# A change to a kernel

A Trainium2 kernel in raw Bass. Each change is traced through the code before it is run; then its result is given, and at the end why.

## The inputs

From the reference program:

~~~python
D_MODEL = 1024
BATCH = 1
SEQ = 256
DEPTH = 1
HEAD_DIM = 64
NSA_HEADS = 8
NSA_GROUPS = 2
NSA_REP = NSA_HEADS // NSA_GROUPS
CMP_BLOCK = 32
CMP_STRIDE = 16
CMP_HIDDEN = 256
SEL_BLOCK = 64
SEL_TOPK = 16
NSA_WINDOW = 512
NSA_QBLOCK = 128
SWA_HEADS = 8
SWA_KV_HEADS = 2
SWA_REP = SWA_HEADS // SWA_KV_HEADS
SWA_WINDOW = 128
SWA_QBLOCK = 128
D_FF = 4 * D_MODEL
NUM_BUCKETS = 32
MAX_DISTANCE = 1024
N_BIAS_HEADS = NSA_HEADS + SWA_HEADS
RMS_EPS = 1e-6
NSA_Q_DIM = NSA_HEADS * HEAD_DIM
NSA_KV_DIM = NSA_GROUPS * HEAD_DIM
SWA_Q_DIM = SWA_HEADS * HEAD_DIM
SWA_KV_DIM = SWA_KV_HEADS * HEAD_DIM
IN_SIZES = (NSA_Q_DIM,) + (NSA_KV_DIM,) * 6 + (3 * NSA_HEADS, SWA_Q_DIM, SWA_KV_DIM, SWA_KV_DIM, D_MODEL, D_MODEL)
IN_DIM = int(sum(IN_SIZES))
IN_OFFSETS = tuple(int(o) for o in np.cumsum(IN_SIZES)[:-1])
EPS = 1e-6
POOL_WINDOWS = (2, 4, 8, 16)
POOL_GROUPS = 4
POOL_WIDTH = D_MODEL // 2
POOL_GROUP_DIM = POOL_WIDTH // POOL_GROUPS
DN_HEADS = 8
CONV_WIDTH = 4
def setup_inputs(seed=0):
    out = dict(first_inputs(seed))
    for name, value in second_inputs(seed + 1).items():
        if name != "x":
            out[name + "_2"] = value
    return out
def setup_inputs(seed=0):
    import zlib
    import numpy as np
    out = dict(_drawn_inputs(seed))
    spreads = {}
    factors = {'attn_sinks': 6.288, 'dn_norm_w_2': 4.043, 'ffn_norm_w_2': 2.957}
    for name, (base, spread) in spreads.items():
        noise = np.random.default_rng([zlib.crc32(name.encode()), seed]).standard_normal(out[name].shape)
        drawn = base * np.exp(spread * noise) if base else spread * noise
        out[name] = jnp.asarray(drawn.astype(out[name].dtype))
    for name, factor in factors.items():
        out[name] = (out[name] * factor).astype(out[name].dtype)
    return out
~~~

## The kernel

This version passes the check below. Parts that the changes do not touch are left out, as marked.

~~~python
import math
import numpy as np
import concourse.bass as bass
from concourse import mybir
from concourse.alu_op_type import AluOpType as ALU
F32 = mybir.dt.float32
F32R = mybir.dt.float32r
U32 = mybir.dt.uint32
ACT = mybir.ActivationFunctionType
AX = mybir.AxisListType.X
P = 128
SEQ = 256
TT = SEQ // P
D = 1024
KC = D // P
HEADS = 8
HD = 64
CMP_BLOCK, CMP_STRIDE = 32, 16
N_CMP = (SEQ - CMP_BLOCK) // CMP_STRIDE + 1
# ... lines 20 to 24 left out
CONV_TAPS = 4
# ... lines 26 to 37 left out
CONST = {}
# ... lines 39 to 47 left out
PARAM = {}
for _name, _n in (("g_mix", KC), ("g_mlp", KC), ("g_mix2", KC), ("pool_scale", 4), ("conv_w", 24 * CONV_TAPS),
# ... lines 50 to 56 left out
SPLIT_SLABS = ((0, "q_nsa", "features"), (1, "k_att", "features"), (2, "v_att", "rows"), (3, "q_swa", "features"),
               (4, "gate_a0", "features"), (5, "gate_a1", "features"), (6, "cmp_kv", "features"), (9, "gate_b0", "features"),
               (10, "gate_b1", "features"), (13, "w_out", "rows"), (14, "w_out", "rows")) \
    + tuple((15 + s, f"mlp_in{s}", "features") for s in range(8)) + tuple((23 + s, "mlp_out", "rows") for s in range(8)) \
    + tuple((31 + s, f"qkv{s}", "features") for s in range(6))
OUT_HALF = 18
MLP_HALF = OUT_HALF + 4
# ... lines 64 to 70 stand in the diff
def t5_bucket_bounds():
    first = list(range(16))
    for b in range(16, 32):
        first.append(math.ceil(16 * 64 ** ((b - 16) / 16) - 1e-6))
    return first
def shape_constants():
    out = np.zeros((P, N_CONST), np.float32)
    def put(name, a):
        lo, n = CONST[name]
        out[:, lo:lo + n] = np.asarray(a, np.float32).reshape(-1, n)
# ... lines 81 to 110 left out
def build(nc, x, consts, params, gains, weights, keys_in, experts, out):
# ... lines 112 to 120 left out
    h_tok = sb("residual", [P, TT, D])
    uT = sb("normed_T", [P, KC, SEQ])
    gain_bc = sb("gain_rows", [P, 2, D])
    stat = sb("norm_stats", [P, 3, 8, 16])
    WORK = 30240
    work = sb("work", [P, WORK])
    small = sb("small", [P, 384])
    psum = nc.alloc_psum_tensor("psum", [P, 8, 512], F32)
    bias_dram = nc.dram_tensor("bias_rows_dram", [2, HEADS, BIAS_ROW], F32)
    def C(name):
        lo, n = CONST[name]
        return cst[:, lo:lo + n]
    def PR(name):
        lo, n = PARAM[name]
        return par[:, lo:lo + n]
    def view(tensor, lo, *dims):
        n = int(np.prod(dims))
        names = [f"d{i}" for i in range(len(dims))]
        v = tensor[:, lo:lo + n]
        if len(dims) == 1:
            return v
        return v.rearrange(f"p ({' '.join(names)}) -> p {' '.join(names)}",
                           **{a: s for a, s in zip(names[1:], dims[1:])})
    def bc(ap, shape, axis):
        return ap.unsqueeze(axis).to_broadcast(shape)
# ... lines 146 to 152 left out
    u_hi = split_part("mlp_in_hi", "normed_T", 0, [P, KC, SEQ])
    u_lo = split_part("mlp_in_lo", "work", 16384, [P, KC, SEQ])
    mixed_hi = split_part("mixed_hi", "work", 6144, [P, KC, SEQ])
    mixed_lo = split_part("mixed_lo", "work", 22528, [P, KC, SEQ])
# ... lines 157 to 183 left out
    X = view(work, 0, UNITS, P)
# ... lines 185 to 211 left out
    wT_q = [view(work, lo, HEADS, 4, CHUNK) for lo in (16480, 2048)]
    dn_T = z_T
    dn_up_at = (8288, 26208, None, 20576)
    u2_hi = split_part("mixer_in_hi", "work", 18528, [P, KC, SEQ])
# ... lines 216 to 222 stand in the diff
    keys = view(work, 14432, 16, N_KEYS)
    dot_junk = view(work, 16480, D)
    result = xn
    routing = 17504
    mixer_constants = CONST["ones"][0]
    slots = [view(work, lo, 2 * D) for lo in (20480, 22528, 24576, 26624, 4096, 10240, 8192)] \
        + [cst[:, mixer_constants:mixer_constants + 2 * D], view(work, 12288, 2 * D)] \
        + [ring[:, r, half * 2 * D:(half + 1) * 2 * D] for r in (0, 1, 2) for half in range(2)] \
        + [uT[:, :, :].rearrange("p k n -> p (k n)"), view(work, 2048, 2 * D), view(work, 14432, 2 * D)]
# ... lines 232 to 238 left out
        earlier = [k for k in range(m) if expert_slot[k] == s]
# ... lines 240 to 288 left out
    def S(name):
        if name not in sems:
            sems[name] = nc.alloc_semaphore(name)
        return sems[name]
    bank_full = [nc.alloc_semaphore(f"bank{b}_full") for b in range(8)]
    bank_free = [nc.alloc_semaphore(f"bank{b}_free") for b in range(8)]
    slab_in = [nc.alloc_semaphore(f"slab{r}_loaded") for r in range(RING)]
    slot_in = [nc.alloc_semaphore(f"expert_slot{s}_loaded") for s in range(len(slots))]
    filled = {}
    fills = [0] * 8
    slab_last = []
    def full(eng, name, bank=0):
        b, n = filled[name, bank]
        eng.wait_ge(bank_full[b], n)
        return psum[:, b, :]
    def freeing(eng):
        def free(ins, name, bank=0):
            b, n = filled[name, bank]
            ins.then_inc(bank_free[b], 1)
            eng.wait_ge(bank_free[b], n)
        return free
    signalled = {}
    def landed(eng, name):
        signalled[name] = signalled.get(name, 0) + 1
        eng.wait_ge(S(name), signalled[name])
# ... lines 314 to 321 stand in the diff
        return 2 * (n // 4) + n % 2, n % 4 // 2
    ATT = ((0, 1), (1, 1), (2, 1), (0, 0), (1, 0), (2, 0))
    def groups(n):
        return ((0, 4), (4, 8), (8, 12), (12, 16)) if n < UNITS - 1 else ((0, 4), (4, 8), (8, 12), (12, 14), (14, 16))
# ... lines 326 to 347 left out
    def half_views(h):
        n, name, cut = SPLIT_SLABS[h // 2]
        kcs = 4 if name == "mlp_out" else KC
        hi = w_hi[HI_PLACES[h]][:, :].rearrange("p (k n) -> p k n", k=KC if cut == "features" else kcs // 2)
        loaded, low = (t[:, n % RING, :].rearrange("p (k n) -> p k n", k=kcs) for t in (ring, w_lo))
        if cut == "features":
            part = slice((h % 2) * 256, (h % 2) * 256 + 256)
            return loaded[:, :, part], low[:, :, part], hi
        part = slice((h % 2) * kcs // 2, (h % 2 + 1) * kcs // 2)
        return loaded[:, part, :], low[:, part, :], hi
    def half_read(eng, h):
        n, name, cut = SPLIT_SLABS[h // 2]
        if name == "mlp_out":
            eng.wait_ge(S("mlp_out_half_read"), h - HIDDEN_HALF + 1)
# ... lines 362 to 366 left out
    with block as block:
        @block.tensor
        def _(pe):
# ... lines 370 to 372 left out
            def open_bank(name, i=0):
                while next_bank[0] in held_banks:
                    next_bank[0] = (next_bank[0] + 1) % 8
                b = next_bank[0]
                next_bank[0] = (b + 1) % 8
                if fills[b]:
                    pe.wait_ge(bank_free[b], fills[b])
                fills[b] += 1
                filled[name, i] = (b, fills[b])
                return psum[:, b, :]
            def close_bank(ins, name, i=0):
                ins.then_inc(bank_full[filled[name, i][0]], 1)
# ... lines 385 to 389 left out
            def slab_read(name, i=0):
                slab_last.append(filled[name, i])
            def mm(o, l, r, start=True, stop=True):
                return nc.tensor.matmul(o, l, r, start=start, stop=stop)
            ident = C("ident")
            def transposes(name, src, n_banks=4, norm=None, scale=None):
                banks = [open_bank(name, i) for i in range(n_banks)]
                for t in range(TT):
                    if norm is not None:
                        pe.wait_ge(S("normed_ready"), TT * norm + t + 1)
                    for i in range(n_banks):
                        for a in range(2):
                            c = 2 * i + a
                            o, rows = banks[i][:, a * SEQ + t * P:a * SEQ + (t + 1) * P], src[:, t, c * P:(c + 1) * P]
# ... lines 404 to 409 stand in the diff
                for i in range(n_banks):
                    ps = open_bank(name, i)
                    for a in range(min(2, groups - 2 * i)):
                        f = (2 * i + a) * P
                        for k in range(kcs):
                            if after and i == a == 0 and k % 2 == 0:
                                drained(pe, after, k // 2)
                            ins = mm(ps[:, a * SEQ:(a + 1) * SEQ], w[:, k, f:f + P], moving[:, k, :], k == 0, k == kcs - 1)
# ... lines 418 to 420 left out
                slab_read(name, n_banks - 1)
            split_n = [0]
            def take_half():
                h = split_n[0]
                split_n[0] += 1
                if h % 2 == 0:
                    assert slab_n[0] == SPLIT_SLABS[h // 2][0]
                    slab_n[0] += 1
                if h in DVE_HALVES:
                    pe.wait_ge(S("vector_weight_lo_ready"), DVE_HALVES.index(h) + 1)
                else:
                    pe.wait_ge(S("weight_lo_ready"), h + 1 - sum(g < h for g in DVE_HALVES))
                _, lo, hi = half_views(h)
                return hi, lo
# ... lines 435 to 438 left out
            def split_features(name, groups=4, after=None, src=(u_hi, u_lo), between={}):
                for i in range(2):
                    if 2 * i in between:
                        between[2 * i]()
                    hi, lo = take_half()
                    ps = open_bank(name, i)
                    for a in range(min(2, groups - 2 * i)):
                        if a and 2 * i + a in between:
                            between[2 * i + a]()
                        f = slice(a * P, (a + 1) * P)
                        for k in range(KC):
                            if after and i == a == 0 and k % 2 == 0:
                                drained(pe, after, k // 2)
                            ins = three(ps[:, a * SEQ:(a + 1) * SEQ], hi[:, k, f], lo[:, k, f], src[0][:, k, :], src[1][:, k, :],
# ... lines 453 to 465 stand in the diff
                            ins = three(banks[t][:, 0:width], src_hi[:, c, tok], src_lo[:, c, tok], hi[:, k, 0:width], lo[:, k, 0:width],
                                        c == 0, c == KC - 1)
                        if part:
                            close_bank(ins, name, bank + t)
                slab_read(name, bank + 1)
            pe.wait_ge(S("constants_loaded"), 16)
            transposes("mix_T", normed, norm=0)
            split_features("q_nsa", after="mix_T")
# ... lines 474 to 476 left out
            for table in range(2):
                ps = open_bank("bias", table)
                close_bank(mm(ps[0:HEADS, 0:BIAS_ROW], PR("rel_bias")[0:33, table * HEADS:(table + 1) * HEADS], buckets[0:33, table, :]),
# ... lines 480 to 482 left out
            def att_scores(n):
                br, t = ATT[n]
                width = (t + 1) * P
# ... lines 486 to 603 left out
            def up_proj(name, src, kcs, between={}):
                w = take_slab().rearrange("p (k n) -> p k n", k=kcs)
                for i in range(4):
                    ps = open_bank(name, i)
                    for a in range(2):
# ... lines 609 to 611 left out
                        for k in range(kcs):
                            ins = mm(ps[:, a * SEQ:(a + 1) * SEQ], w[:, k, f:f + P], src[:, k, :], k == 0, k == kcs - 1)
                    close_bank(ins, name, i)
                slab_read(name, 3)
            up_proj("up_swa", o_swa_T, 4, {1: compressed_probs_T, 3: compressed_out, 7: o_nsa_transposes})
            for i in range(2):
# ... lines 618 to 634 stand in the diff
                        for half in range(2):
                            b = filled["mlp_out", 2 * t + half][0]
                            cols = slice(half * 512, (half + 1) * 512)
                            ins = three(psum[:, b, :], hidden_hi[:, f, tok], hidden_lo[:, f, tok], hi[:, k, cols], lo[:, k, cols],
# ... lines 639 to 651 stand in the diff
                for t in range(TT):
                    for a in range(4):
                        cols = slice(8 * t + 2 * a, 8 * t + 2 * a + 2)
                        if s < 2:
                            ins = mm(ps[:, cols], square_buf[:, s % 2, a, t * P:(t + 1) * P], C("ones")[:, 0:2])
                        else:
                            for c in range(2):
                                tokens = slice(t * P + c * CHUNK, t * P + (c + 1) * CHUNK)
# ... lines 660 to 666 stand in the diff
                    for t in range(TT):
                        for k in range(KC):
                            ins = mm(ps[:, t * 16:(t + 1) * 16], uT[:, k, t * P:(t + 1) * P], w[:, k, :], k == 0, k == KC - 1)
                    close_bank(ins, "beta_a")
                if s >= 2:
                    square_sums(s - 2)
            feature_major("xa", uT, KC)
            pe.wait_ge(S("g_ready"), 1)
            ps = open_bank("g_sums")
            for t in range(TT):
                mm(ps[:, t * 8:(t + 1) * 8], C("tri"), g_log[:, t, :])
            for t in range(TT):
                ins = mm(ps[:, 16 + t * 8:16 + (t + 1) * 8], C("chunk_ones"), g_log[:, t, :])
# ... lines 680 to 833 left out
            def expert_in_T(t):
                pe.wait_ge(S("normed_ready"), TT * 3 + t + 1)
# ... lines 836 to 935 left out
        def _(dve):
# ... lines 937 to 939 left out
            def settle(ins):
                chained[0] += 1
                ins.then_inc(S("vector_chain"), 1)
                dve.wait_ge(S("vector_chain"), chained[0])
# ... lines 944 to 950 left out
            def scaled(n, t, src, dst, gain=None, sem="normed_ready"):
                r = stat[:, 2, n, t:t + 1]
                if gain is None:
                    ins = V.tensor_scalar(dst[:, t, :], src[:, t, :], r, None, ALU.mult)
                else:
                    ins = V.scalar_tensor_tensor(out=dst[:, t, :], in0=src[:, t, :], scalar=r, in1=gain, op0=ALU.mult, op1=ALU.mult)
                ins.then_inc(S(sem), 1)
                landed(dve, sem)
            def scale_diagonal(n, t, dst):
                rstd_done(dve, n, t)
                V.tensor_scalar(dst[:, t, :], C("ident"), stat[:, 2, n, t:t + 1], None, ALU.mult).then_inc(S("normed_ready"), 1)
                landed(dve, "normed_ready")
# ... lines 963 to 969 stand in the diff
                for half in range(2):
# ... lines 971 to 986 stand in the diff
            mean_squares(0, h_tok, range(TT), work[:, 4096:4096 + D])
            rstd_done(dve, 0)
            for t in range(TT):
                scaled(0, t, h_tok, normed)
            dve.wait_ge(S("parameters_loaded"), 16)
            g_mix = PR("g_mix")
            for i in range(4):
                ps = full(dve, "mix_T", i)
                for a in range(2):
                    c = 2 * i + a
                    last = V.tensor_scalar(u_hi[:, c, :], ps[:, a * SEQ:(a + 1) * SEQ], g_mix[:, c:c + 1], None, ALU.mult)
                settle(last)
                for a in range(2):
                    c = 2 * i + a
                    last = V.scalar_tensor_tensor(out=u_lo[:, c, :], in0=ps[:, a * SEQ:(a + 1) * SEQ], scalar=g_mix[:, c:c + 1],
                                                  in1=u_hi[:, c, :].bitcast(F32), op0=ALU.mult, op1=ALU.subtract)
                free(last, "mix_T", i)
            def vector_weight_low(h):
                dve.wait_ge(S("weight_hi_ready"), h + 1)
                loaded, low, high = half_views(h)
                V.tensor_tensor(low, loaded, high.bitcast(F32), ALU.subtract).then_inc(S("vector_weight_lo_ready"), 1)
                landed(dve, "vector_weight_lo_ready")
            vector_weight_low(DVE_HALVES[0])
            def att_softmax(n):
                br, t = ATT[n]
                width = (t + 1) * P
# ... lines 1013 to 1038 left out
            def att_combine(n):
# ... lines 1040 to 1042 left out
                dst = o_swa[:, t, :] if br == 2 else (o_nsa[:, t, :] if br == 0 else o_tmp)
# ... lines 1044 to 1048 left out
            def drain_cmp_in():
                for kv in range(2):
                    ps = full(dve, "cmp_kv", kv).rearrange("p (g m c l) -> p g m c l", g=2, c=8, l=2)
                    for lp in range(2):
                        rows = slice(lp * HD, (lp + 1) * HD)
                        for a in range(2):
                            for g in range(2):
                                dst = cmp_in[rows, kv, a * 8:(a + 1) * 8, g * 16:g * 16 + N_CMP]
                                last = V.tensor_copy(dst, ps[rows, g, a:a + N_CMP, :, lp].transpose([0, 2, 1]))
                    free(last, "cmp_kv", kv)
                    V.tensor_copy(cmp_in[:, kv, :, 15], PR("pos_k" if kv == 0 else "pos_v")).then_inc(S("cmp_in_ready"), 1)
# ... lines 1060 to 1070 left out
            for kv in range(2):
                drained(dve, "cmp_hid", kv)
                dve.wait_ge(S("cmp_act_zero"), 1)
                for jh in range(2):
                    hv = cmp_hid[:, kv, jh, :].rearrange("p (g n) -> p g n", g=2)
                    av = cmp_act[:, kv, jh, :].rearrange("p (g n) -> p g n", g=2)
                    last = V.tensor_scalar(av[:, :, 0:N_CMP], hv[:, :, 0:N_CMP], cmp_hid[:, kv, jh, 15:16], None, ALU.add)
                last.then_inc(S("cmp_pre_ready"), 1)
# ... lines 1079 to 1082 left out
            for jh in range(2):
                for g in range(2):
                    last = V.tensor_copy(cmp_rep[:, jh, g * 4:(g + 1) * 4, :],
                                         bc(cmp_act[:, 1, jh, g * 16:(g + 1) * 16], [P, 4, 16], 1))
            last.then_inc(S("cmp_rep_ready"), 1)
# ... lines 1088 to 1103 left out
            V.tensor_tensor(sv, sv, bc(cmp_max, [P, TT, HEADS, 16], 3), ALU.subtract).then_inc(S("cmp_shifted_ready"), 1)
# ... lines 1105 to 1128 left out
            for i in range(4):
# ... lines 1130 to 1133 left out
                settle(V.tensor_tensor(mixed_T[:, c, :], mixed_T[:, c, :], gate_a[:, c, :], ALU.add))
                settle(V.tensor_copy(mixed_hi[:, c, :], mixed_T[:, c, :]))
                V.tensor_tensor(mixed_lo[:, c, :], mixed_T[:, c, :], mixed_hi[:, c, :].bitcast(F32), ALU.subtract).then_inc(S("mixed_ready"), 1)
                landed(dve, "mixed_ready")
# ... lines 1138 to 1149 stand in the diff
                    drained(dve, f"mlp_in{s}", i)
                    hid = hidden[:, f:f + 2, :]
                    settle(V.tensor_tensor(hid, hid, hid, ALU.mult))
                    settle(V.tensor_copy(hidden_hi[:, f:f + 2, :], hid))
# ... lines 1154 to 1176 stand in the diff
                    c = 4 * s + 2 * i
                    dve.wait_ge(S("qkv_copied"), 2 * s + i + 1)
                    ps = full(dve, f"qkv{s}", i)
                    for a in range(2):
                        last = V.tensor_scalar(post[:, c + a, :], ps[:, a * SEQ:(a + 1) * SEQ], cw[:, c + a, CONV_TAPS - 1:CONV_TAPS], None, ALU.mult)
                    free(last, f"qkv{s}", i)
                    drained(dve, f"qkv{s}", i)
                for j in range(CONV_TAPS - 1):
                    for a in range(4):
                        c = 4 * s + a
                        last = V.scalar_tensor_tensor(out=post[:, c, :], in0=pre[:, c, j:j + SEQ], scalar=cw[:, c, j:j + 1],
                                                      in1=post[:, c, :], op0=ALU.mult, op1=ALU.add)
                    if j < CONV_TAPS - 2:
                        settle(last)
                last.then_inc(S("conv_ready"), 1)
# ... lines 1192 to 1232 left out
            V.tensor_tensor(win_b[:, :, 16:272], win_b[:, :, 16:272], xa[:, :, 16:272], ALU.subtract).then_inc(S("pooled_ready"), 1)
# ... lines 1234 to 1239 left out
            V.tensor_tensor(k_dec, g_last, g_cum, ALU.subtract).then_inc(S("k_dec_log_ready"), 1)
# ... lines 1241 to 1256 left out
            for G in range(4):
# ... lines 1258 to 1261 left out
                for a in range(4):
                    last = V.scalar_tensor_tensor(out=Dm[:, 4 * G + a, :], in0=ps[:, a, :], scalar=beta_r2[:, t, h0 + a:h0 + a + 1],
# ... lines 1264 to 1301 left out
            for c in range(N_CHUNKS):
                t, r = c // 2, (c % 2) * CHUNK
                rows = slice(r, r + CHUNK)
                for hg in range(2):
                    u = slice(t * HEADS + hg * 4, t * HEADS + hg * 4 + 4)
                    if c > 0:
                        ps = full(dve, f"o{c}", hg).rearrange("p (a n) -> p a n", a=4)
                        V.tensor_tensor(v_tok[rows, u, :], v_tok[rows, u, :], ps[rows, :, :], ALU.subtract).then_inc(S("new_values_ready"), 1)
                        landed(dve, "new_values_ready")
                if c < N_CHUNKS - 1:
                    for hg in range(2):
                        hs = slice(hg * 4, hg * 4 + 4)
                        ps = full(dve, f"kv{c}", hg).rearrange("p (a n) -> p a n", a=4)
                        if c == 0:
                            last = V.tensor_copy(state[:, hs, :], ps)
                            free(last, f"kv{c}", hg)
                        else:
                            for a in range(4):
                                h = hg * 4 + a
                                last = V.scalar_tensor_tensor(out=state[:, h, :], in0=state[:, h, :],
# ... lines 1322 to 1351 left out
            for t in range(TT):
                u = slice(t * HEADS, (t + 1) * HEADS)
                V.tensor_tensor(o_tok[:, u, :], o_tok[:, u, :], bc(stat[:, 2, 5, u], [P, HEADS, P], 2), ALU.mult).then_inc(S("o_normed_ready"), 1)
# ... lines 1355 to 1357 left out
            def gate_outputs(t):
                for i in range(2):
                    ps = full(dve, "dn_T", 2 * t + i).rearrange("p (a c n) -> p a c n", a=4, c=2)
                    z = z_T[:, 4 * i:4 * i + 4, t * P:(t + 1) * P].rearrange("p a (c n) -> p a c n", c=2)
                    for c in range(2):
                        last = V.scalar_tensor_tensor(out=z[:, :, c, :], in0=ps[:, :, 1 - c, :], scalar=PR("dn_norm"), in1=z[:, :, c, :],
# ... lines 1364 to 1371 left out
            def add_dn(j, t):
                f, tok = slice(2 * j, 2 * j + 2), slice(t * P, (t + 1) * P)
# ... lines 1374 to 1376 left out
                V.tensor_tensor(mixed2_T[:, f, tok], mixed2_T[:, f, tok], gate_b2[:, f, tok], ALU.add).then_inc(S("mixed2_ready"), 1)
# ... lines 1378 to 1380 left out
            def add_mixer(t, half):
# ... lines 1382 to 1386 left out
                if half:
                    ins.then_inc(S("normed_ready"), 1)
# ... lines 1389 to 1398 left out
            def route(n, stage):
# ... lines 1400 to 1423 left out
                elif stage == 6:
# ... lines 1425 to 1427 left out
                    for h in range(2):
                        last = V.tensor_tensor(hot[:, h, :, :], bc(pos_f[:, h, :], [P, 16, 16], 2), bc(C("iota"), [P, 16, 16], 1), ALU.is_equal)
                    chain(last)
                else:
                    for h in range(2):
                        last = V.tensor_tensor(hot[:, h, :, :], hot[:, h, :, :], bc(top_f[:, h, :], [P, 16, 16], 1), ALU.mult)
# ... lines 1434 to 1455 left out
            def add_experts(t):
                dve.wait_ge(S("up_used"), (UNITS - 2 * (TT - 1 - t)) * TOPK)
                for half in range(2):
                    cols = slice(half * 512, (half + 1) * 512)
                    last = V.tensor_tensor(h_tok[:, t, cols], psum[:, filled["y", 2 * t + half][0], :], h_tok[:, t, cols], ALU.add)
# ... lines 1461 to 1499 left out
        def _(act):
            free = freeing(act)
            A = nc.scalar
            def copy(out_, in_, scale=1.0):
                return A.activation(out_, in_, ACT.Copy, scale=scale)
# ... lines 1505 to 1507 left out
            def weight_high(h):
                n = SPLIT_SLABS[h // 2][0]
                before = [g for g in range(h) if HI_PLACES[g] == HI_PLACES[h]]
                if before:
                    half_read(act, before[-1])
# ... lines 1513 to 1525 stand in the diff
            full(act, "mix_T", 3)
            weight_high(2)
            scale = float(HD) ** -0.5
            for i in range(2):
                ps = full(act, "q_nsa", i)
                free(copy(q_nsa[:, 2 * i:2 * i + 2, :].rearrange("p a n -> p (a n)"), ps, scale), "q_nsa", i)
                weight_high(3 + i)
            for table in range(2):
                ps = full(act, "bias", table)
                free(copy(bias_rows[0:HEADS, table, :], ps[0:HEADS, 0:BIAS_ROW]), "bias", table)
# ... lines 1536 to 1555 left out
            def att_exp(n):
                br, t = ATT[n]
                width = (t + 1) * P
# ... lines 1559 to 1561 left out
                for h in range(HEADS):
                    s = scores[:, h * width:(h + 1) * width]
                    last = A.activation(s, s, ACT.Exp, bias=neg_max[:, h:h + 1], accum_out=denom[:, h:h + 1])
                last.then_inc(S("probs_ready"), 1)
# ... lines 1566 to 1570 left out
            def drain_gate(name, dst, s, banks=range(2), func=ACT.Sigmoid):
# ... lines 1572 to 1623 left out
            free(copy(cmp_pT.rearrange("p t n -> p (t n)"), ps[:, 0:256]), "cmp_pT")
            weight_high(18)
            weight_high(19)
            for i in range(2):
                ps = full(act, "o_nsa_T", i)
                free(copy(o_nsa_T[:, 2 * i:2 * i + 2, :].rearrange("p a n -> p (a n)"), ps), "o_nsa_T", i)
            weight_high(20)
            weight_high(21)
            act.wait_ge(S("mixed_ready"), 4)
            weight_high(22)
            weight_high(23)
            def squares(n, part, src):
# ... lines 1636 to 1666 stand in the diff
                    c = 4 * s + 2 * i
                    copy(pre[:, c:c + 2, 3:3 + SEQ], ps.rearrange("p (a n) -> p a n", a=2)).then_inc(S("qkv_copied"), 1)
                    if s < 4 or (s, i) == (4, 0):
                        weight_high(QKV_HALF + 3 + 2 * s + i)
# ... lines 1671 to 1746 left out
            for c in range(N_CHUNKS):
# ... lines 1748 to 1754 left out
                for hg in range(2):
                    u = slice(t * HEADS + hg * 4, t * HEADS + hg * 4 + 4)
                    dst = X if c else o_tok
# ... lines 1758 to 1760 left out
            def mixer_squares(t, half):
                drained(act, "mix_out", half * TT + t)
                A.activation(work[:, 29280:29792], h_tok[:, t, half * 512:(half + 1) * 512], ACT.Square, scale=D ** -0.5,
                             accum_out=stat[:, 0, 6, 2 * t + half:2 * t + half + 1]).then_inc(S("norm_squares"), 1)
# ... lines 1765 to 1792 left out
            def gelu(n, k):
                par, (lo, hi) = n % UNIT_BUFS, groups(n)[k]
                act.wait_ge(S("dots_done"), n * TOPK + hi)
                A.activation(acts[:, par, lo:hi], dots[:, par, lo:hi], ACT.Gelu, scale=token_scale(n)).then_inc(S("gelu_ready"), 1)
            def diagonals(n, k):
                par = n % UNIT_BUFS
                act.wait_ge(S("coef_ready"), group_number(n, k) + 1)
                for i in range(*groups(n)[k]):
# ... lines 1801 to 1803 left out
                    A.activation(diags[:, m % DIAGS, :], C("ident"), ACT.Copy, scale=coef[:, par, i:i + 1]).then_inc(S("diag_ready"), 1)
# ... lines 1805 to 1842 left out
        def _(pool):
            free = freeing(pool)
            G_ = nc.gpsimd
            def rstd(n, t=None, width=TT):
                cols = slice(0, width) if t is None else slice(t, t + 1)
                if (n, t) in SQUARES:
                    pool.wait_ge(S("norm_squares"), SQUARES[n, t])
                    sums = stat[:, 0, n, :]
                    mean = sums[:, cols]
                    if n in (1, 3, 6):
                        mean = stat[:, 1, n, 2 + t:3 + t]
                        G_.tensor_tensor(mean, sums[:, 2 * t:2 * t + 1], sums[:, 2 * t + 1:2 * t + 2], ALU.add).then_inc(S("mean_parts"), 1)
                        landed(pool, "mean_parts")
                    G_.tensor_tensor(stat[:, 1, n, cols], mean, C("eps"), ALU.add).then_inc(S("mean_parts"), 1)
                    landed(pool, "mean_parts")
                else:
                    variances[0] += 1
                    pool.wait_ge(S("variance_ready"), variances[0])
                G_.tensor_tensor(stat[:, 2, n, cols], stat[:, 1, n, cols], C("neg_half")[:, 0:cols.stop - cols.start], ALU.pow)\
                    .then_inc(S("rstd_ready"), 1)
                landed(pool, "rstd_ready")
            variances = [0]
            pool.wait_ge(S("constants_loaded"), 16)
            def weight_low(h):
                pool.wait_ge(S("weight_hi_ready"), h + 1)
                loaded, low, high = half_views(h)
                G_.tensor_tensor(low, loaded, high.bitcast(F32), ALU.subtract).then_inc(S("weight_lo_ready"), 1)
                landed(pool, "weight_lo_ready")
            rstd(0)
            for h in range(OUT_HALF + 2):
# ... lines 1873 to 1889 stand in the diff
                drained(pool, f"ssq{2 * kind}")
                G_.tensor_tensor(kq_norms[:, kind, :, :].rearrange("p t h -> p (t h)"), kq_squares[:, kind, :, :].rearrange("p t h -> p (t h)"),
                                 C("neg_half"), ALU.pow).then_inc(S("kq_norms_ready"), 1)
                landed(pool, "kq_norms_ready")
            for G in range(4):
# ... lines 1895 to 1897 left out
                G_.tensor_tensor(Dm[:, u, :], Dm[:, u, :], bc(C("strict_neg"), [P, 4, P], 1), ALU.mult)
                G_.tensor_tensor(DTm[:, u, :], DTm[:, u, :], bc(C("tri"), [P, 4, P], 1), ALU.mult).then_inc(S("masked_decay_ready"), 1)
# ... lines 1900 to 1956 left out
        def _(sp):
            sp.dma_start(h_tok[:, :, :], x.rearrange("(t p) d -> p t d", p=P)).then_inc(S("x_loaded"), 16)
# ... lines 1959 to 1961 left out
            for n in range(N_SLABS):
# ... lines 1963 to 1975 left out
                if n >= RING:
                    b, v = slab_last[slab_before(n)]
                    if b == "mlp":
                        sp.wait_ge(S("mlp_out_half_read"), v)
# ... lines 1980 to 1988 left out
                if n == 3:
                    sp.dma_start(gain_bc[:, :, :], gains[0:2].unsqueeze(0).to_broadcast([P, 2, D])).then_inc(S("gains_loaded"), 16)
                if n == 40:
                    drained(sp, "mlp_out", 3)
                    sp.dma_start(gain_bc[:, :, :], gains[2:4].unsqueeze(0).to_broadcast([P, 2, D])).then_inc(S("gains_loaded"), 16)
# ... lines 1994 to 1997 left out
def lay_out(a):
# ... lines 1999 to 2032 left out
    def put(name, v):
        lo, n = PARAM[name]
# ... lines 2035 to 2071 left out
~~~

## The check

Each version is built for the chip and then run in the instruction-level simulator with its race detector on. The run must end, and the outputs must be finite and agree with the reference within bounds. A version can fail by a data race, a semaphore race, a deadlock, NaN or inf, wrong values, a read of memory that it has not written, or a refusal by the build. The simulator fills memory that was never written with NaN and refuses most reads of bytes that still belong to an earlier tile. The race detector takes semaphore waits and drains, with what follows from them, as order. Queue order serves between TensorE's matmuls and transposes, except in the row-tile case below; on another engine it does not order a compute instruction's write after an earlier compute instruction's read, whatever the distance. It also counts as data races, when nothing orders them, two engines on one PSUM bank and 32-partition quadrant, reads included; two matmuls from different row tiles of one tiling mode into one bank and quadrant; and two Pool instructions in which different Q7 cores both read or both write the same 16 partitions, the cores being counted from each operand's start partition. A wait on an engine's compute instruction covers its earlier compute instructions. Most reads of SBUF or PSUM bytes last written under another tensor's name are refused, padding included.

## Change 1, to the kernel above

~~~diff
--- before.py
+++ after.py
@@ -64,7 +64,7 @@
 HIDDEN_HALF = MLP_HALF + 16
 QKV_HALF = HIDDEN_HALF + 16
 SPLIT_HALVES = 2 * len(SPLIT_SLABS)
-DVE_HALVES = (5, QKV_HALF + 1)
+DVE_HALVES = (5, MLP_HALF + 1, QKV_HALF + 1)
 HI_PLACES = [(22528, 24576, 26624)[h % 3] for h in range(OUT_HALF)] + [0, 2048, 4096, 8192] \
     + [(18432, 20480, 22528)[h % 3] for h in range(QKV_HALF - MLP_HALF)] \
     + [(26624, 22528, 24576)[h % 3] for h in range(SPLIT_HALVES - QKV_HALF)]
@@ -216,7 +216,7 @@
     u2_lo = split_part("mixer_in_lo", "work", 16480, [P, KC, SEQ])
     mixed2_T = view(work, 12384, KC, SEQ)
     mlp_scale = view(work, 26624, TT, P)
-    mixer_scale = view(work, 12384, TT, P)
+    mixer_scale = view(work, 29712, TT, P)
     xn = view(work, 0, TT, D)
     q_peer = view(work, 2048, 2, 4, SEQ)
     key_scores = view(work, 6144, 8, 2, N_KEYS)
@@ -314,8 +314,9 @@
     def drained(eng, name, bank=0):
         b, n = filled[name, bank]
         eng.wait_ge(bank_free[b], n)
-    RSTDS = [(0, None), (1, 0), (1, 1), (2, 0), (2, 1), (3, 0), (3, 1), (4, 0), (4, 1), (5, None), (6, 0), (6, 1), (7, 0), (7, 1)]
-    SQUARES = {(1, 0): 3, (1, 1): 4, (2, 0): 5, (2, 1): 6, (3, 0): 8, (3, 1): 10, (4, 0): 11, (4, 1): 12, (6, 0): 14, (6, 1): 16}
+    RSTDS = [(0, None), (1, 0), (2, 0), (1, 1), (2, 1), (3, 0), (4, 0), (3, 1), (4, 1), (5, None), (6, 0), (6, 1), (7, 0), (7, 1)]
+    BANK_SQUARES = {"w_out": (1, 2, 3, 5), "mlp_out": (7, 8, 10, 11)}
+    SQUARES = {(1, 0): 3, (2, 0): 4, (1, 1): 5, (2, 1): 6, (3, 0): 8, (4, 0): 9, (3, 1): 11, (4, 1): 12, (6, 0): 14, (6, 1): 16}
     def rstd_done(eng, n, t=None):
         eng.wait_ge(S("rstd_ready"), RSTDS.index((n, t)) + 1)
     def unit(n):
@@ -404,6 +405,14 @@
                             ins = nc.tensor.transpose(o, rows, ident) if scale is None else mm(o, rows, scale[:, t, :])
                         if t == TT - 1:
                             close_bank(ins, name, i)
+            def tile_transposes(name, src, norm, scale, t):
+                pe.wait_ge(S("normed_ready"), TT * norm + t + 1)
+                for j in range(2):
+                    ps = open_bank(name, 2 * t + j)
+                    for a in range(4):
+                        c = 4 * j + a
+                        ins = mm(ps[:, a * P:(a + 1) * P], src[:, t, c * P:(c + 1) * P], scale[:, t, :])
+                    close_bank(ins, name, 2 * t + j)
             def feature_major(name, moving, kcs, groups=4, after=None, between=None):
                 w = take_slab().rearrange("p (k n) -> p k n", k=kcs)
                 n_banks = (groups + 1) // 2
@@ -453,13 +462,41 @@
                                         k == 0, k == KC - 1)
                     close_bank(ins, name, i)
                 slab_read(name, 1)
-            def split_rows(name, src_hi, src_lo, width, bank=0, mixed=False):
+            def tile_features(name, halves, src, after, highs, t, banks=range(2)):
+                for i in banks:
+                    hi, lo = halves[i]
+                    ps = psum[:, filled[name, i][0], :] if t else open_bank(name, i)
+                    for a in range(2):
+                        f, o = slice(a * P, (a + 1) * P), ps[:, a * SEQ + t * P:a * SEQ + (t + 1) * P]
+                        for k in range(KC):
+                            if i == a == 0 and k % 4 == 0:
+                                pe.wait_ge(S("u_hi_ready"), highs + 2 * t + k // 4 + 1)
+                            mm(o, hi[:, k, f], src[0][:, k, t * P:(t + 1) * P], k == 0, False)
+                            mm(o, lo[:, k, f], src[0][:, k, t * P:(t + 1) * P], False, False)
+                        for k in range(KC):
+                            if i == a == 0 and k % 4 == 0:
+                                drained(pe, after, 2 * t + k // 4)
+                            ins = mm(o, hi[:, k, f], src[1][:, k, t * P:(t + 1) * P], False, k == KC - 1)
+                    if t:
+                        close_bank(ins, name, i)
+            def tile_boundary(branch, norm, scale, name, highs, src=(u_hi, u_lo)):
+                tile_transposes(branch, h_tok, norm, scale, 0)
+                halves = [take_half(), take_half()]
+                tile_features(name, halves, src, branch, highs, 0, (0, ))
+                tile_transposes(branch, h_tok, norm, scale, 1)
+                tile_features(name, halves, src, branch, highs, 0, (1, ))
+                tile_features(name, halves, src, branch, highs, 1)
+                slab_read(name, 1)
+            def split_rows(name, src_hi, src_lo, width, bank=0, mixed=False, by_tile=False):
                 banks = [open_bank(name, bank + t) for t in range(TT)]
-                for part in range(2):
-                    hi, lo = take_half()
+                parts = []
+                for tiles, part in (((0, ), 0), ((0, ), 1), ((1, ), 0), ((1, ), 1)) if by_tile else ((range(TT), 0), (range(TT), 1)):
+                    if 0 in tiles:
+                        parts.append(take_half())
+                    hi, lo = parts[part]
                     if mixed:
                         pe.wait_ge(S("mixed_ready"), 2 * part + 2)
-                    for t in range(TT):
+                    for t in tiles:
                         tok = slice(t * P, (t + 1) * P)
                         for k in range(KC // 2):
                             c = part * KC // 2 + k
@@ -618,17 +655,16 @@
                 drained(pe, "o_nsa_T", i)
             up_proj("up_nsa", o_nsa_T, 4)
             for half in range(2):
-                split_rows("w_out", mixed_hi, mixed_lo, 512, half * TT, mixed=True)
-            transposes("mlp_T", h_tok, norm=1, scale=mlp_scale)
-            for s in range(8):
-                split_features(f"mlp_in{s}", after=None if s else "mlp_T")
+                split_rows("w_out", mixed_hi, mixed_lo, 512, half * TT, mixed=True, by_tile=half == 1)
+            tile_boundary("mlp_T", 1, mlp_scale, "mlp_in0", 0)
+            for s in range(1, 8):
+                split_features(f"mlp_in{s}")
             for t in range(TT):
                 for half in range(2):
                     open_bank("mlp_out", 2 * t + half)
-            for j in range(16):
-                hi, lo = take_half()
+            def mlp_half(j, hi, lo, tiles):
                 pe.wait_ge(S("hidden_ready"), j + 1)
-                for t in range(TT):
+                for t in tiles:
                     tok = slice(t * P, (t + 1) * P)
                     for k in range(2):
                         f = 2 * j + k
@@ -639,13 +675,18 @@
                                         f == 0, f == 31)
                             if f == 31:
                                 close_bank(ins, "mlp_out", 2 * t + half)
-                if j < 15:
-                    ins.then_inc(S("mlp_out_half_read"), 1)
-                    if j % 2:
-                        slab_last.append(("mlp", j + 1))
-                else:
-                    slab_read("mlp_out", 3)
-            transposes("mix2_T", h_tok, norm=2, scale=mixer_scale)
+                return ins
+            for j in range(14):
+                hi, lo = take_half()
+                mlp_half(j, hi, lo, range(TT)).then_inc(S("mlp_out_half_read"), 1)
+                if j % 2:
+                    slab_last.append(("mlp", j + 1))
+            last_halves = [take_half(), take_half()]
+            for t in range(TT):
+                for j in (14, 15):
+                    mlp_half(j, *last_halves[j - 14], (t, ))
+            slab_read("mlp_out", 3)
+            tile_boundary("mix2_T", 2, mixer_scale, "qkv0", 4, (u2_hi, u2_lo))
             def square_sums(s):
                 pe.wait_ge(S("squares_ready"), s + 1)
                 ps = open_bank(f"ssq{s}")
@@ -660,7 +701,8 @@
                                 ins = mm(ps[(1 - c) * CHUNK:(2 - c) * CHUNK, cols], square_buf[:, s % 2, a, tokens], C("ones")[:, 0:2])
                 close_bank(ins, f"ssq{s}")
             for s in range(6):
-                split_features(f"qkv{s}", after=None if s else "mix2_T", src=(u2_hi, u2_lo))
+                if s:
+                    split_features(f"qkv{s}", src=(u2_hi, u2_lo))
                 if s == 0:
                     ps = open_bank("beta_a")
                     w = PR("w_ba").rearrange("p (k n) -> p k n", k=KC)
@@ -963,7 +1005,7 @@
             def branch_gain(name, bank, t, half, gain):
                 cols = slice(half * 512, (half + 1) * 512)
                 ps = full(dve, name, bank)
-                dve.wait_ge(S("norm_squares"), (6 if name == "mlp_out" else 0) + bank + 1)
+                dve.wait_ge(S("norm_squares"), BANK_SQUARES[name][bank])
                 settle(V.tensor_tensor(branch_out[:, t, cols], ps, gain[:, cols], ALU.mult))
             def add_branch(n, name, banks, t):
                 rstd_done(dve, n, t)
@@ -971,16 +1013,24 @@
                     cols = slice(half * 512, (half + 1) * 512)
                     free(V.scalar_tensor_tensor(out=h_tok[:, t, cols], in0=branch_out[:, t, cols], scalar=stat[:, 2, n, t:t + 1],
                                                 in1=h_tok[:, t, cols], op0=ALU.mult, op1=ALU.add), name, banks[half])
-            def drain_T_low(name, gain):
-                g = PR(gain)
-                for i in range(4):
-                    ps = full(dve, name, i)
-                    dve.wait_ge(S("u_hi_ready"), i + 1)
-                    for a in range(2):
-                        c = 2 * i + a
-                        last = V.scalar_tensor_tensor(out=u_lo[:, c, :], in0=ps[:, a * SEQ:(a + 1) * SEQ], scalar=g[:, c:c + 1],
-                                                      in1=u_hi[:, c, :].bitcast(F32), op0=ALU.mult, op1=ALU.subtract)
-                    free(last, name, i)
+            def drain_T_low(t):
+                g = PR("g_mlp")
+                for j in range(2):
+                    ps = full(dve, "mlp_T", 2 * t + j)
+                    dve.wait_ge(S("u_hi_ready"), 2 * t + j + 1)
+                    for a in range(4):
+                        c, tok = 4 * j + a, slice(t * P, (t + 1) * P)
+                        last = V.scalar_tensor_tensor(out=u_lo[:, c, tok], in0=ps[:, a * P:(a + 1) * P], scalar=g[:, c:c + 1],
+                                                      in1=u_hi[:, c, tok].bitcast(F32), op0=ALU.mult, op1=ALU.subtract)
+                    free(last, "mlp_T", 2 * t + j)
+            def drain_mixer_in(t):
+                g = PR("g_mix2")
+                for j in range(2):
+                    ps = full(dve, "mix2_T", 2 * t + j)
+                    c, tok = slice(4 * j, 4 * j + 4), slice(t * P, (t + 1) * P)
+                    dve.wait_ge(S("u_hi_ready"), 4 + 2 * t + j + 1)
+                    settle(V.tensor_tensor(uT[:, c, tok], ps.rearrange("p (a n) -> p a n", a=4), bc(g[:, c], [P, 4, P], 2), ALU.mult))
+                    free(V.tensor_tensor(u2_lo[:, c, tok], uT[:, c, tok], u2_hi[:, c, tok].bitcast(F32), ALU.subtract), "mix2_T", 2 * t + j)
             V.memset(cmp_act.rearrange("p a b c -> p (a b c)"), 0.0).then_inc(S("cmp_act_zero"), 1)
             landed(dve, "cmp_act_zero")
             dve.wait_ge(S("x_loaded"), 16)
@@ -1138,12 +1188,15 @@
             dve.wait_ge(S("gains_loaded"), 16)
             branch_gain("w_out", 0, 0, 0, gain_bc[:, 0, :])
             branch_gain("w_out", 1, 1, 0, gain_bc[:, 0, :])
-            for t in range(TT):
-                branch_gain("w_out", 2 + t, t, 1, gain_bc[:, 0, :])
-                add_branch(1, "w_out", (t, 2 + t), t)
-            for t in range(TT):
-                scale_diagonal(2, t, mlp_scale)
-            drain_T_low("mlp_T", "g_mlp")
+            branch_gain("w_out", 2, 0, 1, gain_bc[:, 0, :])
+            add_branch(1, "w_out", (0, 2), 0)
+            vector_weight_low(DVE_HALVES[1])
+            scale_diagonal(2, 0, mlp_scale)
+            branch_gain("w_out", 3, 1, 1, gain_bc[:, 0, :])
+            add_branch(1, "w_out", (1, 3), 1)
+            drain_T_low(0)
+            scale_diagonal(2, 1, mlp_scale)
+            drain_T_low(1)
             for s in range(8):
                 for i in range(2):
                     f = 4 * s + 2 * i
@@ -1154,23 +1207,18 @@
                     V.tensor_tensor(hidden_lo[:, f:f + 2, :], hid, hidden_hi[:, f:f + 2, :].bitcast(F32), ALU.subtract)\
                         .then_inc(S("hidden_ready"), 1)
                     landed(dve, "hidden_ready")
+            vector_weight_low(DVE_HALVES[2])
             for half in range(2):
                 branch_gain("mlp_out", half, 0, half, gain_bc[:, 1, :])
             add_branch(3, "mlp_out", (0, 1), 0)
+            scale_diagonal(4, 0, mixer_scale)
             for half in range(2):
                 branch_gain("mlp_out", 2 + half, 1, half, gain_bc[:, 1, :])
-            scale_diagonal(4, 0, mixer_scale)
             add_branch(3, "mlp_out", (2, 3), 1)
-            vector_weight_low(DVE_HALVES[1])
+            drain_mixer_in(0)
             scale_diagonal(4, 1, mixer_scale)
+            drain_mixer_in(1)
             settle(V.memset(pre[:, :, 0:3], 0.0))
-            g_mix2 = PR("g_mix2")
-            for i in range(4):
-                ps = full(dve, "mix2_T", i)
-                dve.wait_ge(S("u_hi_ready"), 4 + i + 1)
-                c = slice(2 * i, 2 * i + 2)
-                settle(V.tensor_tensor(uT[:, c, :], ps.rearrange("p (a n) -> p a n", a=2), bc(g_mix2[:, c], [P, 2, SEQ], 2), ALU.mult))
-                free(V.tensor_tensor(u2_lo[:, c, :], uT[:, c, :], u2_hi[:, c, :].bitcast(F32), ALU.subtract), "mix2_T", i)
             cw = PR("conv_w").rearrange("p (c j) -> p c j", j=CONV_TAPS)
             def conv(s):
                 for i in range(2):
@@ -1513,13 +1561,13 @@
                 act.wait_ge(S("first_half_loaded") if h == 0 else slab_in[n % RING], 16 * (n // RING + 1))
                 loaded, _, high = half_views(h)
                 copy(high, loaded).then_inc(S("weight_hi_ready"), 1)
-            def drain_T_high(name, gain, dst=u_hi):
+            def drain_T_high(name, gain, t, dst=u_hi):
                 g = PR(gain)
-                for i in range(4):
-                    ps = full(act, name, i)
-                    for a in range(2):
-                        c = 2 * i + a
-                        last = copy(dst[:, c, :], ps[:, a * SEQ:(a + 1) * SEQ], g[:, c:c + 1])
+                for j in range(2):
+                    ps = full(act, name, 2 * t + j)
+                    for a in range(4):
+                        c = 4 * j + a
+                        last = copy(dst[:, c, t * P:(t + 1) * P], ps[:, a * P:(a + 1) * P], g[:, c:c + 1])
                     last.then_inc(S("u_hi_ready"), 1)
             weight_high(0)
             weight_high(1)
@@ -1636,31 +1684,34 @@
                 A.activation(sq_junk[:, 0:src.shape[1]], src, ACT.Square, scale=D ** -0.5,
                              accum_out=stat[:, 0, n, part:part + 1]).then_inc(S("norm_squares"), 1)
                 landed(act, "norm_squares")
-            def residual_squares(n, name, banks, tiles=range(TT)):
-                for t in tiles:
-                    for b in banks[t]:
-                        drained(act, name, b)
-                    squares(n, t, h_tok[:, t, :])
-            for half in range(2):
-                for t in range(TT):
-                    squares(1, 2 * t + half, full(act, "w_out", half * TT + t))
-            residual_squares(2, "w_out", ((0, 2), (1, 3)))
+            def residual_squares(n, name, banks, t):
+                for b in banks:
+                    drained(act, name, b)
+                squares(n, t, h_tok[:, t, :])
+            squares(1, 0, full(act, "w_out", 0))
+            squares(1, 2, full(act, "w_out", 1))
+            squares(1, 1, full(act, "w_out", 2))
+            residual_squares(2, "w_out", (0, 2), 0)
+            squares(1, 3, full(act, "w_out", 3))
+            drain_T_high("mlp_T", "g_mlp", 0)
+            residual_squares(2, "w_out", (1, 3), 1)
+            drain_T_high("mlp_T", "g_mlp", 1)
             weight_high(24)
-            drain_T_high("mlp_T", "g_mlp")
             for j in range(16):
                 ps = full(act, f"mlp_in{j // 2}", j % 2)
                 free(A.activation(hidden[:, 2 * j:2 * j + 2, :].rearrange("p a n -> p (a n)"), ps, ACT.Relu), f"mlp_in{j // 2}", j % 2)
                 weight_high(MLP_HALF + 3 + j)
-            for h in range(HIDDEN_HALF + 3, QKV_HALF + 1):
+            for h in range(HIDDEN_HALF + 3, QKV_HALF + 2):
                 weight_high(h)
-            for t in range(TT):
-                for half in range(2):
-                    squares(3, 2 * t + half, full(act, "mlp_out", 2 * t + half))
-            residual_squares(4, "mlp_out", ((0, 1), (2, 3)), (0, ))
-            weight_high(DVE_HALVES[1])
-            residual_squares(4, "mlp_out", ((0, 1), (2, 3)), (1, ))
+            for half in range(2):
+                squares(3, half, full(act, "mlp_out", half))
+            residual_squares(4, "mlp_out", (0, 1), 0)
+            for half in range(2):
+                squares(3, 2 + half, full(act, "mlp_out", 2 + half))
+            drain_T_high("mix2_T", "g_mix2", 0, u2_hi)
+            residual_squares(4, "mlp_out", (2, 3), 1)
+            drain_T_high("mix2_T", "g_mix2", 1, u2_hi)
             weight_high(QKV_HALF + 2)
-            drain_T_high("mix2_T", "g_mix2", u2_hi)
             def drain_qkv(s):
                 for i in range(2):
                     ps = full(act, f"qkv{s}", i)
@@ -1873,17 +1924,18 @@
                 if h not in DVE_HALVES:
                     weight_low(h)
             pool.wait_ge(S("mixed_ready"), 4)
-            for h in range(OUT_HALF + 2, MLP_HALF + 2):
+            for h in range(OUT_HALF + 2, MLP_HALF + 1):
                 weight_low(h)
-            for n in (1, 2):
-                for t in range(TT):
+            for t in range(TT):
+                for n in (1, 2):
                     rstd(n, t)
             for h in range(MLP_HALF + 2, QKV_HALF + 1):
                 weight_low(h)
-            for n, t in ((3, 0), (3, 1), (4, 0), (4, 1)):
-                rstd(n, t)
+            for t in range(TT):
+                for n in (3, 4):
+                    rstd(n, t)
             drained(pool, "mix2_T", 3)
-            for h in range(DVE_HALVES[1] + 1, SPLIT_HALVES):
+            for h in range(DVE_HALVES[2] + 1, SPLIT_HALVES):
                 weight_low(h)
             for kind in range(2):
                 drained(pool, f"ssq{2 * kind + 1}")
~~~

### Trace

1. Hunks in order.
   - `DVE_HALVES` gains MLP_HALF+1.
   - `mixer_scale` moves from work column 12384 to 29712.
   - `RSTDS`, `SQUARES` and the new `BANK_SQUARES` renumber `rstd_ready` and `norm_squares`.
   - `tile_transposes`, `tile_features` and `tile_boundary` are new on TensorE (PSUM banks, `u_hi_ready`). `split_rows` gets `by_tile`.
   - The `mlp_out` loop splits at j=14, and `mlp_out_half_read` gets 14 increments instead of 15.
   - qkv0 moves into the boundary.
   - VectorE drains go by token tile, ScalarE squares and drains are reordered, and Pool's `weight_low` and `rstd` orders change.

2. Half numbers. OUT_HALF=18, MLP_HALF=22, HIDDEN_HALF=38, QKV_HALF=54, so `DVE_HALVES` = (5, 23, 55). Pool does 0..19 without 5, then 20..22, 24..54, and 56 on. The halves are disjoint and complete. `take_half` subtracts DVE halves below h: h=24 waits 25−2=23, and Pool's count after half 24 is 5+17+1=23. VectorE runs 5, 23, 55 in that order, which matches `index(h) + 1`.

3. Does any wait want more than 14 on `mlp_out_half_read`? `HI_PLACES` indexes each segment from 0. MLP half 22+h' takes (18432, 20480, 22528)[h'%3], so halves 51, 52, 53 sit at 22528, 18432, 20480. Half 55 (second of the QKV segment) takes 22528, and its predecessor is 51, waiting 51−38+1=14. Halves 52 and 53 wait on 49 and 50, values 12 and 13. Half 54 at 26624 follows half 17. The `("mlp", j + 1)` entries of `slab_last` reach 14. The 14 increments from j=0..13 meet all of these. Places 18432 and 20480 are not reused by QKV halves, so the missing 15 is not wanted there.

4. Squares, in ScalarE order: (1,0)=1, (1,2)=2, (1,1)=3, (2,0)=4, (1,3)=5, (2,1)=6, (3,0)=7, (3,1)=8, (4,0)=9, (3,2)=10, (3,3)=11, (4,1)=12. `w_out` banks 0..3 are read at 1, 2, 3, 5, and `mlp_out` banks at 7, 8, 10, 11. Both agree with `BANK_SQUARES`, so VectorE reads a bank only after ScalarE has left it. `SQUARES` values 3, 4, 5, 6, 8, 9, 11, 12 each cover both parts. Pool's `for t` / `for n` gives (1,0),(2,0),(1,1),(2,1), then (3,0),(4,0),(3,1),(4,1), as in `RSTDS`.

5. `normed_ready`. It holds 2 after `scaled`. The four diagonals raise it to 3, 4, 5, 6. `TT * norm + t + 1` gives 3, 4 for norm 1 and 5, 6 for norm 2.

6. `split_rows` by tile: (0,part 0), (0,part 1), (1,part 0), (1,part 1). `take_half` runs only in the first two trips, and `parts[part]` is reused for tile 1. Each tile starts at c==0 in its own bank and closes when `part` is 1. Nothing is left open.

7. Accumulation in `tile_features`. Bank 0, t=0 runs a=0 at columns 0:128, then a=1 at 256:384. At t=1 come 128:256 and 384:512. Each group runs to `k == KC - 1` of the src[1] pass before the next start. The Trainium skill's PSUM page says a `first_mm` clears bits over the whole bank and not data, so a finished neighbour keeps its sums. The transposes between go to other banks. No group is open at a clear.

8. Inputs of those matmuls. For t=1, k=0 and k=4 wait `u_hi_ready` at highs+3 and +4, and `drained` on banks 2 and 3. ScalarE increments once per four chunks, after the last copy. `drain_T_low` and `drain_mixer_in` wait for that increment before touching the same PSUM bank, so the two readers do not meet. Bank 1's matmuls come later on the same queue than bank 0's waits.

9. Deadlock at the first boundary?
   - Call w_out's banks B0..B3, supposing none held: mlp_T 0,1 take B4, B5; mlp_in0 bank 0 takes B6; mlp_T 2,3 take B7, B0; mlp_in0 bank 1 takes B1.
   - B0 is freed by `add_branch(1, "w_out", (0, 2), 0)` and B1 by the tile 1 call. VectorE reaches both before `drain_T_low(0)`, and they need only w_out matmuls already ahead on TensorE.
   - ScalarE's `residual_squares(2, "w_out", (0, 2), 0)` waits on the tile 0 add, which needs squares 3, already issued.
   - VectorE's `vector_weight_low(23)` needs `weight_hi_ready` 24, and `weight_high(23)` precedes the squares.
   - `scale_diagonal(2, 1)` needs square 6, which ScalarE issues after draining mlp_T tile 0, whose transposes wait only for `normed_ready` 3. The chain ends.

10. Second boundary. mlp_in1..7 take 14 banks, so mlp_out is at B0..B3, mix2_T at B4, B5, then B7, B0, and qkv0 at B6, B1. B0 and B1 are tile 0's, freed early. VectorE now does half 55 before any `mlp_out` gain. ScalarE's `weight_high(55)` needs 14 half reads, and these need `hidden_ready` 14, which VectorE has passed. Slab 31's load waits an earlier slab by ring distance, with `("mlp", v)` at most 14 if RING is at least 2 (`ring[:, r]` names r up to 2). TensorE's last halves 52 and 53 need nothing behind half 55. Square 12 follows the mix2_T tile 0 drain, which needs only `normed_ready` 5. It proceeds.

11. Last `mlp_out` halves. `mlp_half(14, …, (0,))`, 15 on tile 0, then both on tile 1: f==31 closes banks 0,1 and later 2,3. `slab_read("mlp_out", 3)` still covers all reads of slab 30.

12. Overlaps in `work`.
    - u2_hi (18528..20576) and u2_lo (16480..18528) cover the places of halves 52 and 53. Their writers wait for a full mix2_T bank, and TensorE completes matmuls in order after `mlp_out`.
    - mlp_scale at 26624..26880 is written during w_out tile 1. w_out reads halves at 0..10240 and mixed_hi/lo at 6144..8192 and 22528..24576, so no contact.
    - Half 55 is written earlier, at 22528..24576. branch_out cannot lie there, because mixed_lo occupied it while the passing w_out gains were written.
    - Half 54 over mlp_scale comes after ScalarE saw mlp_T full.

13. mixer_scale at 29712..29968 is inside WORK 30240. It is written in full per tile by VectorE, under `work`, before TensorE reads it. The diagonal is now written before tile 1 of `mlp_out` is read. Does `sq_junk` overlap it? Its view is left out, as is branch_out's. No printed place reaches 29712 in this phase; halves end at 28672, and `mixer_squares` (29280..29792) comes much later.

14. `pre` memset moves behind the mixer drains. It touches columns 0:3 of each chunk, disjoint from ScalarE's 3:259, and `settle` precedes `conv`. uT is written wholly by VectorE under its own name before beta_a, and TensorE has waited on mix2_T 0..3 by then.

15. Operands. Moving slices of 128 columns, a ScalarE scale `[P, 1]`, and VectorE ops with one PSUM and one SBUF tensor are legal forms; `bc(g[:, c], [P, 4, P], 2)` matches 4×128 columns.

16. Weighing. Counts, banks and order close on every printed line. The riskiest new access is mixer_scale at 29712 beside the unprinted `sq_junk`. The riskiest closed one is half 55's early write, closed by `h - HIDDEN_HALF + 1` = 14. The forecast is a pass, with an unseen overlap giving a data race as the main alternative.

Verdict before the run: it passes the check (chance of passing: 82 in 100).

### Result

The version passed the check. It also gave the right result on a Trainium2 chip.

## Why change 1 passed

A near version failed with a data race:

~~~text
PsumBankConflict: PSUM bank conflict (core 0): DVE READ(psum) and the earlier Activation READ(psum) both use PSUM bank 5, partitions 0-31, and nothing orders them: the earlier instruction is Activation instruction #211 and engine DVE is only synchronized with Activation instructions through #207.
Prior Instruction I-9627 : ACT Activation out=[dt.float32r@mixer_in_hi_65_set+768:[[2048, 128], [1, 128]]] in=[dt.float32@psum_set+2944:[[4096, 128], [1, 128]], 0, dt.float32@parameters_set+19:[[1221, 128], [1, 1]], 0] func=ActivationFunctionType.Copy  update:S[u_hi_ready]++1
[cut]
~~~

From that version to this one:

~~~diff
--- before.py
+++ after.py
@@ -1029,6 +1029,6 @@
                     ps = full(dve, "mix2_T", 2 * t + j)
                     c, tok = slice(4 * j, 4 * j + 4), slice(t * P, (t + 1) * P)
+                    dve.wait_ge(S("u_hi_ready"), 4 + 2 * t + j + 1)
                     settle(V.tensor_tensor(uT[:, c, tok], ps.rearrange("p (a n) -> p a n", a=4), bc(g[:, c], [P, 4, P], 2), ALU.mult))
-                    dve.wait_ge(S("u_hi_ready"), 4 + 2 * t + j + 1)
                     free(V.tensor_tensor(u2_lo[:, c, tok], uT[:, c, tok], u2_hi[:, c, tok].bitcast(F32), ALU.subtract), "mix2_T", 2 * t + j)
             V.memset(cmp_act.rearrange("p a b c -> p (a b c)"), 0.0).then_inc(S("cmp_act_zero"), 1)
~~~

The easiest place to break was the new `drain_mixer_in`. ScalarE's `drain_T_high` and VectorE read the same `mix2_T` bank, and `full` orders each only after TensorE. What separates the two readers is `dve.wait_ge(S("u_hi_ready"), 4 + 2 * t + j + 1)`, placed before the first VectorE read. `mlp_T` accounts for counts 1 to 4, so the waits ask for 5, 6, 7 and 8. ScalarE increments only after its fourth copy of a bank.

The near version had that wait one line lower. It still guarded the read of `u2_hi`, but the `uT` multiply had already read `ps`. Its message fits: `psum_set+2944` is bank 5, column 384, and `mixer_in_hi_65_set+768` is chunk 3, token 0. That is the copy with j=0, a=3, t=0, which carries `S[u_hi_ready]++1`. DVE was synchronised only through #207, not #211. The other side is likely the `uT` multiply; the printed part says only `DVE READ(psum)`.

The rule comes from the check and the message: two engines on one bank and quadrant need order, reads included. The Trainium skill's PSUM page agrees, having measured ScalarE-read against VectorE-read as an error on trn2; no chip run of the near version is shown. The kernel before the change was protected by `dve.wait_ge(S("u_hi_ready"), 4 + i + 1)` before its own read.

The trace in hindsight. The forecast was right. Step 8 decided it: both drains "wait for that increment before touching the same PSUM bank"; step 16 did not rank this first.

Step 9 is false in "they need only w_out matmuls": the adds start with `rstd_done`, at `rstd_ready` 2 and 4, and half 23's low part stands between them. Also false are "wait only for `normed_ready` 3" (step 9) and "needs only `normed_ready` 5" (step 10): `open_bank` also waits on `bank_free`. Step 12's "cover the places of halves 52 and 53" is false for 53: of 20480..22528 only 20480..20576 is overlapped. Step 4's "each cover both parts" fits only norms 1 and 3: norms 2 and 4 have one part per tile.

The unprinted `sq_junk` and `branch_out` places (steps 12, 13) and RING (step 10) rested on left-out lines. The run shows no conflict there. Why `mixer_scale` moves (step 13) remains a guess.

To carry over. When a drain shared by two engines is rewritten, check that the wait on the first engine's increment stands before the second engine's first read of the PSUM bank, not merely before it reads the first engine's SBUF output.
